# A change to a kernel

A Trainium2 kernel in Tile. Each change is traced through the code before it is run; then its result is given, and at the end why.

## The inputs

From the reference program:

~~~python
D_MODEL = 1024
BATCH = 1
SEQ = 512
DEPTH = 1
HEAD_DIM = 64
SWA_HEADS = 8
SWA_KV_HEADS = 2
SWA_GROUP = SWA_HEADS // SWA_KV_HEADS
WINDOW = 128
DIFF_HEADS = 4
DIFF_VDIM = 2 * HEAD_DIM
BLOCK = 128
D_FF = 2816
CONV_WIDTH = 3
RMS_EPS = 1e-6
NEG_INF = -1e30
SWA_Q = SWA_HEADS * HEAD_DIM
SWA_KV = SWA_KV_HEADS * HEAD_DIM
DIFF_QK = DIFF_HEADS * 2 * HEAD_DIM
DIFF_V = DIFF_HEADS * DIFF_VDIM
IN_COLS = SWA_Q + 2 * SWA_KV + 2 * DIFF_QK + DIFF_V + 2 * D_MODEL
kernel_name = "hybrid_swa_sink_diffattn_alibi_convffn_adaln"
_drawn_inputs = setup_inputs
def setup_inputs(seed: int = 0) -> dict:
    key = jax.random.key(seed)
    ks = jax.random.split(key, 20)
    nrm = lambda k, shape, s: jax.random.normal(k, shape, jnp.float32) * s
    D = D_MODEL
    return {
        "x": nrm(ks[0], (BATCH, SEQ, D), 1.0),
        "c": nrm(ks[1], (BATCH, D), 1.0),
        "w_ada": nrm(ks[2], (DEPTH, D, 6 * D), 0.5 * D ** -0.5),
        "b_ada": nrm(ks[3], (DEPTH, 6 * D), 0.02),
        "norm1_g": 1.0 + nrm(ks[4], (DEPTH, D), 0.02),
        "w_in": nrm(ks[5], (DEPTH, D, IN_COLS), D ** -0.5),
        "swa_sinks": nrm(ks[6], (DEPTH, SWA_HEADS), 1.0),
        "diff_lambda": nrm(ks[7], (DEPTH, 4, HEAD_DIM), 0.1),
        "diff_subln_g": 1.0 + nrm(ks[8], (DEPTH, DIFF_VDIM), 0.02),
        "w_branch_swa": nrm(ks[9], (DEPTH, SWA_Q, D), SWA_Q ** -0.5),
        "w_branch_diff": nrm(ks[10], (DEPTH, DIFF_V, D), DIFF_V ** -0.5),
        "w_out": nrm(ks[11], (DEPTH, D, D), D ** -0.5),
        "norm2_g": 1.0 + nrm(ks[12], (DEPTH, D), 0.02),
        "w_up": nrm(ks[13], (DEPTH, D, 2 * D_FF), D ** -0.5),
        "conv_w": nrm(ks[14], (DEPTH, CONV_WIDTH, D_FF), CONV_WIDTH ** -0.5),
        "conv_b": nrm(ks[15], (DEPTH, D_FF), 0.02),
        "w_down": nrm(ks[16], (DEPTH, D_FF, D), D_FF ** -0.5),
        "final_g": 1.0 + nrm(ks[17], (D,), 0.02),
    }
def setup_inputs(seed=0):
    import zlib
    import numpy as np
    out = dict(_drawn_inputs(seed))
    spreads = {}
    factors = {'norm1_g': 8.0,
     'swa_sinks': 100.505,
     'diff_lambda': 3.973,
     'diff_subln_g': 27.309,
     'norm2_g': 8.0,
     'conv_b': 22.233,
     'final_g': 24.826}
    for name, (base, spread) in spreads.items():
        noise = np.random.default_rng([zlib.crc32(name.encode()), seed]).standard_normal(out[name].shape)
        drawn = base * np.exp(spread * noise) if base else spread * noise
        out[name] = __import__('jax').numpy.asarray(drawn.astype(out[name].dtype))
    for name, factor in factors.items():
        out[name] = (out[name] * factor).astype(out[name].dtype)
    return out
~~~

## The kernel

This version passes the check below. Parts that the changes do not touch are left out, as marked.

~~~python
from contextlib import ExitStack
import concourse.bass as bass
import concourse.tile as tile
from concourse import mybir
from concourse.masks import make_identity
from concourse._compat import with_exitstack
F32 = mybir.dt.float32
F32R = mybir.dt.float32r
AF = mybir.ActivationFunctionType
ALU = mybir.AluOpType
PSUM = bass.MemoryType.PSUM
P = 128
D = 1024
S = 512
KT = D // P
NT = S // P
DFF = 2816
FT = DFF // P
EPS = 1e-6
NEG = -1e30
LAM_INIT = 0.2
SWA_PAIRS = 4
DIFF_HEADS = 4
WB = 3
HP = 100000
ST = 6
ADA_LAG = 1
ADA_EVERY = 8
ADA_START = 4
V_LAG = 13
STAT_LAG = 10
# ... lines 32 to 38 stand in the diff
COL_KA = 512
COL_VA = 640
COL_QD = 768
COL_KD = 1280
COL_VD = 1792
COL_GA = 2304
COL_GD = 3328
@with_exitstack
def kernel_body(
    ctx: ExitStack,
    tc: tile.TileContext,
    x: bass.AP,
    c: bass.AP,
    w_ada: bass.AP,
    b_ada: bass.AP,
    norm1_g: bass.AP,
    w_in: bass.AP,
    swa_sinks: bass.AP,
    diff_lambda: bass.AP,
    diff_subln_g: bass.AP,
    w_branch_swa: bass.AP,
    w_branch_diff: bass.AP,
    w_out: bass.AP,
    norm2_g: bass.AP,
    w_up: bass.AP,
    conv_w: bass.AP,
    conv_b: bass.AP,
    w_down: bass.AP,
    final_g: bass.AP,
    out: bass.AP,
):
    nc = tc.nc
    xd, wada, win, wout, wup, wdown = x[0], w_ada[0], w_in[0], w_out[0], w_up[0], w_down[0]
    wba, wbd, od = w_branch_swa[0], w_branch_diff[0], out[0]
    def pool(name, bufs=1, space=None, stack=ctx):
        kw = {} if space is None else {"space": space}
        return stack.enter_context(tc.tile_pool(name=name, bufs=bufs, reuse_waits="tile", **kw))
    cpool = pool("const")
    big = pool("big")
    wp = pool("w")
    ps = pool("ps", space=PSUM)
    def bank(tag, bufs, shape, name, dt=F32):
# ... lines 81 to 85 left out
    def tbank(name, shape=(P, S)):
        return bank("t", 2, list(shape), name)
    def vbank(name):
        return bank("v", 1, [P, S], name)
    def raw_tile(shape, name):
        return wp.tile(shape, F32, tag="raw", bufs=4, name=name)
    def split_pair(raw, shape, name):
        hi = wp.tile(shape, F32R, tag="whi", bufs=WB, name=name + "_h")
        lo = wp.tile(shape, F32R, tag="wlo", bufs=WB, name=name + "_l")
        split(hi, lo, raw)
        return hi, lo
    def split(hi, lo, src):
        nc.scalar.copy(hi, src)
        nc.vector.tensor_sub(lo, src, hi.bitcast(F32))
    def mm3(o, lh, ll, rh, rl, start, stop):
        nc.tensor.matmul(o, lh, rh, start=start, stop=False)
        nc.tensor.matmul(o, lh, rl, start=False, stop=False)
        nc.tensor.matmul(o, ll, rh, start=False, stop=stop)
    def mm3_rows(groups):
        for a, b, start, stop in ((0, 0, True, False), (0, 1, False, False), (1, 0, False, True)):
            for o, lhs, rhs in groups:
                nc.tensor.matmul(o, lhs[a], rhs[b], start=start, stop=stop)
    ident = cpool.tile([P, P], F32, name="ident")
    make_identity(nc, ident)
    ones = cpool.tile([P, P], F32, name="ones")
    nc.gpsimd.memset(ones, 1.0)
    warm = cpool.tile([P, 1], F32, name="warm")
    nc.vector.memset(warm, 0.0)
    nc.scalar.activation(warm, warm, AF.Exp)
    onesr = cpool.tile([P, P], F32R, name="onesr")
# ... lines 116 to 134 stand in the diff
    nc.scalar.dma_start(rows[16:24, :], norm1_g[0].rearrange("(a p) -> a p", p=P))
    nc.scalar.dma_start(rows[24:25, :], diff_subln_g)
# ... lines 137 to 144 stand in the diff
            nc.vector.tensor_scalar(ms, ssq, 1.0 / d, EPS, ALU.mult, ALU.add)
        else:
            nc.vector.scalar_tensor_tensor(ms, ssq, 1.0 / d, plus, ALU.mult, ALU.add)
        r0 = wpool.tile([P, n], F32, tag="rs_c", bufs=3, name="r0")
        nc.gpsimd.tensor_tensor(r0, ms, mhalf[:, :n], ALU.pow)
        return ms, r0
    def rstd_end(dst, ms, r0, n, wpool):
        t = wpool.tile([P, n], F32, tag="rs_b", bufs=3, name="rt")
        if n == 1:
            nc.vector.scalar_tensor_tensor(t, r0, r0, ms, ALU.mult, ALU.mult)
        else:
            nc.vector.tensor_mul(t, r0, r0)
            nc.vector.tensor_mul(t, t, ms)
        nc.vector.scalar_tensor_tensor(dst, t, -3.0, r0, ALU.add, ALU.mult)
    def rstd_m2(dst, ssq, n, d, wpool, plus=None):
        rstd_end(dst, *rstd_start(ssq, n, d, wpool, plus), n, wpool)
    def parts_of(n):
        a = big.tile([P, 6, S], F32R, tag=f"h{n}A", name=f"hT{n}A")
        b = big.tile([P, 2, S], F32R, tag=f"h{n}B", name=f"hT{n}B")
        return [a[:, k] for k in range(6)] + [b[:, k] for k in range(2)]
    hTh, hTl = parts_of("h"), parts_of("l")
    p1 = ExitStack()
    pp = pool("p1", stack=p1)
# ... lines 168 to 191 stand in the diff
    )
    nc.sync.dma_start(crow[0:66, :], conv_w[0].rearrange("t (a p) -> (t a) p", p=P))
# ... lines 194 to 245 stand in the diff
            a.rearrange(f, **n)
            for a, f, n in (
                (w0[k][:, 0:512], "p (a i d) -> p i a d", dict(a=2, i=4)),
                (wh[:, 0:512], "p (i a d) -> p i a d", dict(i=4, a=2)),
                (wl[:, 0:512], "p (i a d) -> p i a d", dict(i=4, a=2)),
            )
        ]
    def split_hi(k):
        pl, nb = (wp, WB) if k % 2 == 0 else (pp, 2)
        wh = pl.tile([P, 768], F32R, tag="whi", bufs=nb, name=f"w0h{k}")
        wl = pl.tile([P, 768], F32R, tag="wlo", bufs=nb, name=f"w0l{k}")
        wts[k] = (wh, wl)
        rq, wq, lq = w0_views(k)
        nc.scalar.copy(wq, rq)
        nc.scalar.copy(wh[:, 512:768], w0[k][:, 512:768])
    def split_lo(k, part):
        wh, wl = wts[k]
        if part == 0:
            rq, wq, lq = w0_views(k)
            nc.vector.tensor_tensor(lq, rq, wq.bitcast(F32), ALU.subtract)
        else:
            nc.vector.tensor_sub(wl[:, 512:768], w0[k][:, 512:768], wh[:, 512:768].bitcast(F32))
    hfs, pts = {}, {}
    def h_turn(k):
        pts[k] = tbank(f"xt{k}")
        for t in range(NT):
            nc.tensor.transpose(pts[k][:, t * P : (t + 1) * P], xn[:, t, k * P : (k + 1) * P], ident)
    def h_tile(k):
        hf = pp.tile([P, S], F32, tag="hf", bufs=2, name=f"hf{k}")
        for dst in (hTh[k], hf):
            nc.scalar.activation(dst, pts[k], AF.Identity, bias=mods[k][:, 1:2], scale=mods[k][:, 0:1])
        hfs[k] = hf
    def h_low(k):
        nc.vector.tensor_sub(hTl[k], hfs[k], hTh[k].bitcast(F32))
# ... lines 280 to 295 stand in the diff
        sq = pp.tile([P, D], F32, tag="sq", bufs=1, name=f"sq{t}")
        ss = pp.tile([P, 1], F32, tag="ss", bufs=4, name=f"ss{t}")
# ... lines 298 to 332 stand in the diff
        if nxt:
# ... lines 334 to 364 stand in the diff
            nc.scalar.copy(hi, src)
            nc.vector.tensor_sub(lo, src, hi.bitcast(F32))
        else:
            nc.scalar.activation(hi, src, AF.Copy, scale=scale)
            nc.vector.scalar_tensor_tensor(lo, src, scale, hi.bitcast(F32), ALU.mult, ALU.subtract)
    for i in range(4):
        evac(qa[:, i, 0], qa[:, i, 1], acc6[i], qsc[:, i : i + 1])
# ... lines 372 to 378 stand in the diff
    pv3 = pv.rearrange("p (t d) -> p t d", t=NT)
    for a, cc in ((0, 0), (64, 192)):
        evac(va[:, 0, :, cc : cc + 64], va[:, 1, :, cc : cc + 64], pv3[:, :, a : a + 64])
    pcv = tbank("pcv", (P, 88))
    nc.tensor.transpose(pcv, crow, ident[:88, :88])
    cv = cpool.tile([P, P], F32, name="cv")
    nc.vector.tensor_copy(cv[:, :88], pcv)
    lp = cpool.tile([P, 2, 64], F32, name="lp")
    ls = cpool.tile([P, 2], F32, name="ls")
    nlam = cpool.tile([P, 1], F32, name="nlam")
    nc.vector.tensor_mul(lp, lamv[:, 0:4:2], lamv[:, 1:4:2])
    nc.vector.reduce_sum(ls, lp, axis=mybir.AxisListType.X)
    nc.scalar.activation(ls, ls, AF.Exp)
    nc.vector.tensor_sub(nlam, ls[:, 1:2], ls[:, 0:1])
    nc.vector.tensor_scalar_add(nlam, nlam, -LAM_INIT)
    nsink = cpool.tile([P, 8], F32, name="nsink")
    nc.vector.tensor_scalar_mul(nsink, sink, -1.0)
    def load_cols(src, col, name):
        r = raw_tile([P, KT, P], name)
        nc.sync.dma_start(r, src[:, col : col + P].rearrange("(a p) n -> p a n", p=P))
        return split_pair(r, [P, KT, P], name)
    def proj(o, wts, rh, rl, sl=slice(0, S)):
        wh, wl = wts
        for k in range(KT):
            mm3(o[:, sl], wh[:, k], wl[:, k], rh[:, k, sl], rl[:, k, sl], k == 0, k == KT - 1)
    man = ExitStack()
    man.enter_context(tc.manual_schedule(engines={nc.tensor.engine}))
    units, loaded, later = [], [], []
    current, tick = [], [0]
    def prefetch():
        while units and len(loaded) < 2:
            load, run = units.pop(0)
            loaded.append((load(), run))
    def fill(n):
        for _ in range(n):
            if not current:
                prefetch()
                if loaded:
                    wts, run = loaded.pop(0)
                    current.append(run(wts))
# ... lines 419 to 432 left out
    def after(n, fn):
        later.append([n, fn])
    def steps(o, wts, rhs, nk, k0=0, cl=slice(0, P)):
        wh, wl = wts
# ... lines 437 to 443 left out
    def swa_scores(i, n0):
        if n0 == 0:
            c = pairs[i] = Pair()
            c.mx, c.nm, c.lsum, c.es = (
                ap.tile([P, 2, NT], F32, tag=t, bufs=2, name=f"{t}{i}") for t in ("mx", "nm", "lsum", "es")
            )
            c.sb = [ap.tile([P, 2, P], F32, tag="st0", bufs=2, name=f"st{i}_0")]
            c.sb += [ap.tile([P, 2, 256], F32, tag="st", bufs=ST, name=f"st{i}_{n}") for n in range(1, NT)]
# ... lines 452 to 454 left out
        for n in (n0, n0 + 1):
            w = P if n == 0 else 2 * P
            k0 = max(0, n - 1) * P
            qs, ks = slice(n * P, (n + 1) * P), slice(k0, k0 + w)
# ... lines 459 to 466 left out
        for n in (n0, n0 + 1):
            w = P if n == 0 else 2 * P
            for j in range(2):
                with tc.high_priority(offset=HP):
                    nc.vector.tensor_tensor_reduce(
                        c.sb[n][:, j, :w], sps[j][:, n - n0, :w], dsw[:, 256 - w : 256], 1.0, -3e38, ALU.add, ALU.max,
                        c.mx[:, j, n : n + 1],
                    )
    def swa_softmax(i):
        with tc.high_priority(offset=HP):
            c = pairs[i]
            for j in range(2):
                h = i + 4 * j
                slope = 2.0 ** -(h + 1)
                nc.vector.tensor_scalar(c.nm[:, j], c.mx[:, j], -slope, nsink[:, h : h + 1], ALU.mult, ALU.min)
                nc.scalar.activation(c.es[:, j], c.nm[:, j], AF.Exp, bias=sink[:, h : h + 1])
                for n in range(NT):
                    w = P if n == 0 else 2 * P
                    nc.scalar.activation(
                        c.sb[n][:, j, :w], c.sb[n][:, j, :w], AF.Exp, bias=c.nm[:, j, n : n + 1], scale=slope,
# ... lines 487 to 490 left out
                for n in range(NT):
                    w = P if n == 0 else 2 * P
                    nc.vector.tensor_scalar_mul(c.sb[n][:, j, :w], c.sb[n][:, j, :w], c.lsum[:, j, n : n + 1])
    def swa_transpose(i, j):
# ... lines 495 to 497 left out
        for b in range(2):
            wb = 512 if b == 0 else 384
            tp = tbank(f"tp{i}_{j}_{b}")
            for m in range(wb // P):
                kb, n = 2 * b + m // 2, 2 * b + m // 2 + m % 2
                off = (kb - max(0, n - 1)) * P
                nc.tensor.transpose(tp[:, m * P : (m + 1) * P], c.sb[n][:, j, off : off + P], ident)
            with tc.high_priority(offset=HP):
                evac(ph[:, b * 512 : b * 512 + wb], pl[:, b * 512 : b * 512 + wb], tp[:, :wb])
        c.pT.append((ph, pl))
    def swa_values(i):
        o = vbank(f"oa{i}")
        for j in range(2):
            ph, pl = pairs[i].pT[j]
            vs = slice(P * j, P * j + P)
            for kb in (0, 2, 1, 3):
                w = P if kb == 3 else 2 * P
                mm3(
                    o[:, kb * P : kb * P + w],
                    va[:, 0, kb, vs], va[:, 1, kb, vs],
# ... lines 518 to 522 left out
    def add_head(h):
        def q(wts):
            t = heads[h] = ap.tile([P, 6, S], F32R, tag="qkv", bufs=2, name=f"qkv{h}")
            o = fbank(f"pq{h}")
            yield from steps(o, wts, hT, KT)
            evac(t[:, 0], t[:, 1], o, 2.0 ** (2 * h - 1))
        def k(wts):
            t = heads[h]
            o = fbank(f"pk{h}")
            yield from steps(o, wts, hT, KT)
            evac(t[:, 2], t[:, 3], o)
        def v(wts):
            t = heads[h]
            o = fbank(f"pw{h}")
            yield from steps(o, wts, hT, KT)
            vT = ap.tile([P, S], F32, tag="tmp", bufs=2, name=f"vT{h}")
            nc.scalar.copy(vT, o)
            def turn():
                pv = tbank(f"pv{h}")
                for m in range(NT):
                    nc.tensor.transpose(pv[:, m * P : (m + 1) * P], vT[:, m * P : (m + 1) * P], ident)
                evac(t[:, 4], t[:, 5], pv)
            after(V_LAG, turn)
        for run, col in ((q, COL_QD), (k, COL_KD), (v, COL_VD)):
            units.append((lambda col=col: load_cols(win, col + h * P, f"w{col}_{h}"), run))
    AW = 384
    def diff_scores(*ss):
        ops = []
        for s in ss:
            h, n = divmod(s, NT)
# ... lines 553 to 565 left out
            ops.append((s, sps, w))
        for s, sps, w in ops:
            h, n = divmod(s, NT)
            mx = ap.tile([P, 2], F32, tag="dmx", bufs=3, name=f"dmx{h}_{n}")
            pm = []
            for m in range(2):
                st = ap.tile([P, w], F32, tag="st", bufs=ST, name=f"sd{h}_{n}_{m}")
                with tc.high_priority(offset=HP):
                    nc.vector.tensor_tensor_reduce(
                        st, sps[m], ddf[:, 512 - w : 512], 1.0, -3e38, ALU.add, ALU.max, mx[:, m : m + 1]
                    )
                pm.append(st)
            scored[s] = mx, pm
    def diff_softmax(s):
        with tc.high_priority(offset=HP):
            h, n = divmod(s, NT)
# ... lines 582 to 585 left out
            for m in range(2):
                nc.scalar.activation(
                    pm[m], pm[m], AF.Exp, bias=mx[:, m : m + 1], scale=slope, accum_out=lsum[:, m : m + 1]
# ... lines 589 to 592 left out
            nc.vector.scalar_tensor_tensor(pm[0], pm[0], lsum[:, 0:1], pm[1], ALU.mult, ALU.add)
            probs[s] = pm[0]
    def diff_transpose(s):
        h, n = divmod(s, NT)
        if n == 0:
            aTs[h] = [ap.tile([P, 1664], F32R, tag=g, bufs=2, name=f"{g}{h}") for g in ("aTh", "aTl")]
        tp = tbank(f"td{h}_{n}")
        for k in range(n + 1):
            nc.tensor.transpose(tp[:, k * P : (k + 1) * P], probs[s][:, k * P : (k + 1) * P], ident)
        hi, lo = (a.rearrange("p (b q) -> p b q", q=P)[:, n : 4 * n + 1 : 3] for a in aTs[h])
        with tc.high_priority(offset=HP):
            evac(hi, lo, tp[:, : (n + 1) * P].rearrange("p (k q) -> p k q", q=P))
    def diff_values(h):
        t, (aTh, aTl) = heads[h], aTs[h]
        o = vbank(f"od{h}")
        for k in range(NT):
            q0 = k * P
            mm3(
                o[:, q0:], t[:, 4, k * P : (k + 1) * P], t[:, 5, k * P : (k + 1) * P],
                aTh[:, k * AW + q0 : k * AW + 512], aTl[:, k * AW + q0 : k * AW + 512],
                k == 0, k == NT - 1,
# ... lines 614 to 617 left out
        nc.scalar.activation(of, o, AF.Copy, scale=sublnc)
        def stats():
            pss = tbank(f"pss{h}", (P, NT))
            for n in range(NT):
                nc.tensor.matmul(pss[:, n : n + 1], sq[:, n * P : (n + 1) * P], ones[:, 0:1], start=True, stop=True)
            rs = ap.tile([P, NT], F32, tag="drs", bufs=2, name=f"drs{h}")
            rstd_m2(rs, pss, NT, P, ap)
            def spread():
                rb = tbank(f"rb{h}")
                for n in range(NT):
                    nc.tensor.transpose(rb[:, n * P : (n + 1) * P], rs[:, n : n + 1].to_broadcast([P, P]), ident)
# ... lines 629 to 632 left out
    mod_rows = tc.dram_tile([4, D], F32, name="mod_rows")
    def ada_rows():
        for idx in range(4):
            for hf in range(2):
                c0 = (2 + idx) * D + hf * S
                ac = big.tile([P, S], F32, tag="sq2", name=f"arow{idx}{hf}")
                for k in range(0, KT, 2):
                    r = raw_tile([P, 2, S], f"ra{idx}{hf}_{k}")
                    nc.sync.dma_start(r, wada[k * P : (k + 2) * P, c0 : c0 + S].rearrange("(a p) n -> p a n", p=P))
                    with tc.high_priority(offset=HP // 2):
                        for a in range(2):
                            cc = cs[:, k + a : k + a + 1]
                            if k + a == 0:
                                nc.vector.tensor_scalar_mul(ac, r[:, a], cc)
                            else:
                                nc.vector.scalar_tensor_tensor(ac, r[:, a], cc, ac, ALU.mult, ALU.add)
                    yield
                ah = big.tile([P, S], F32R, tag="g2b0", name=f"arh{idx}{hf}")
                al = big.tile([P, S], F32R, tag="g2b1", name=f"arl{idx}{hf}")
                split(ah, al, ac)
                after(ADA_LAG, lambda idx=idx, hf=hf, ac=ac, ah=ah, al=al: ada_spread(idx, hf, ac, ah, al))
    def ada_spread(idx, hf, ac, ah, al):
        pr = tbank(f"pr{idx}{hf}")
        nc.tensor.matmul(pr, onesr, ah, start=True, stop=False)
        nc.tensor.matmul(pr, onesr, al, start=False, stop=True)
        row = ac[0:1, :]
        nc.scalar.copy(row, pr[0:1, :])
        nc.gpsimd.dma_start(mod_rows[idx : idx + 1, hf * S : (hf + 1) * S], row)
    pair_w = {}
    def add_gate_a(j):
        def gate(wts):
            o = fbank(f"pga{j}")
            yield from steps(o, wts, hT, KT)
            nc.scalar.activation(ta[:, j], o, AF.Tanh, scale=0.5)
        def load():
            if j % 2 == 0:
                r = raw_tile([P, 4, 2 * P], f"wba{j}")
# ... lines 670 to 676 left out
        def branch(wts):
            o = fbank(f"pA{j}")
            rhs = [[outa[b][:, k] for k in range(4)] for b in range(2)]
            yield from steps(o, wts, rhs, 4, cl=slice(j % 2 * P, j % 2 * P + P))
            nc.vector.scalar_tensor_tensor(ta[:, j], ta[:, j], 1.0, o, ALU.add, ALU.mult)
        units.append((lambda: load_cols(win, COL_GA + j * P, f"wga{j}"), gate))
        units.append((load, branch))
# ... lines 684 to 693 left out
    for i in range(SWA_PAIRS):
        more = i + 1 < SWA_PAIRS
        if more:
# ... lines 697 to 701 left out
        if more:
            swa_scores(i + 1, 2)
        fill(SWA_FILL[5])
        if more:
# ... lines 706 to 711 left out
    outd = [big.tile([P, 4, S], F32R, tag=f"kv{x}", name=f"outd{x}") for x in "AB"]
    ta = big.tile([P, KT, S], F32, tag="qa", name="ta")
# ... lines 714 to 719 left out
    for s in range(4 * DIFF_HEADS):
        h, n = divmod(s, NT)
# ... lines 722 to 727 left out
        nxt = {0: (), 1: (s + 1,), 2: (s + 1,), 3: (s + 1, s + 2)}[n] if s < 15 else ()
        if nxt:
            diff_scores(*nxt)
        fill(DIFF_FILL[2])
        diff_transpose(s)
        for z in nxt:
# ... lines 734 to 737 left out
    for j in range(4, KT):
# ... lines 739 to 750 left out
    mgh, mgl = ([mg[k // 2][b][:, k % 2] for k in range(KT)] for b in range(2))
    tdall = gpart(2, [P, 3, S], "tdall")
    tds = {}
    def add_gate_d(j):
        def gate(wts):
            o = fbank(f"pgd{j}")
            yield from steps(o, wts, hT, KT)
            tds[j] = tdall[:, j % 3]
            nc.scalar.activation(tds[j], o, AF.Tanh, scale=0.5)
        units.append((lambda: load_cols(win, COL_GD + j * P, f"wgd{j}"), gate))
    def add_merge(j):
        def load():
            if j % 2 == 0:
                r = raw_tile([P, 4, 2 * P], f"wbd{j}")
# ... lines 765 to 770 left out
        def branch(wts):
            o = sbank(f"pB{j}")
            rhs = [[outd[b][:, k] for k in range(4)] for b in range(2)]
            yield from steps(o, wts, rhs, 4, cl=slice(j % 2 * P, j % 2 * P + P))
            td = tds[j]
            nc.vector.scalar_tensor_tensor(td, td, 1.0, o, ALU.add, ALU.mult)
            nc.vector.tensor_add(td, td, ta[:, j])
            split(mgh[j], mgl[j], td)
        units.append((load, branch))
    for j in range(KT):
# ... lines 781 to 783 left out
    add_merge(KT - 1)
# ... lines 785 to 790 left out
    man.close()
    def brow(dst, src):
        nc.gpsimd.dma_start(dst, src.partition_broadcast(P))
    TAIL = 3
    xnp = [gpart(i, [P, 2, D], f"xn{i}") for i in range(2)]
    g1b = gpart(4, [P, D], "g1b")
    g1bias = xnp[0][:, 0]
    brow(g1b, mod_rows[0])
    brow(g1bias, b_ada[0, 2 * D : 3 * D])
# ... lines 800 to 803 left out
    nc.gpsimd.dma_start(m2[16:32, :], b_ada[0, 3 * D : 5 * D].rearrange("(a p) -> a p", p=P))
    nc.gpsimd.dma_start(m2[32:40, :], norm2_g[0].rearrange("(a p) -> a p", p=P))
    pm2 = tbank("pm2", (P, 40))
    nc.tensor.transpose(pm2, m2, ident[:40, :40])
# ... lines 808 to 811 left out
    nc.vector.scalar_tensor_tensor(a2c, a2c, 1.0, c2[:, 32:40], ALU.add, ALU.mult)
    nc.vector.tensor_scalar_mul(a2c, a2c, -0.5)
    x1 = big.tile([P, NT, D], F32, tag="qa", name="x1")
    for t in range(NT):
        nc.sync.dma_start(x1[:, t], xd[t * P : (t + 1) * P, :])
    def eight(name):
        return [
            [tbank(name + "0"), tbank(name + "1")],
# ... lines 820 to 823 left out
    def load_rows(src, k, name, gate):
        r = raw_tile([P, D], name)
        nc.sync.dma_start(r, src[k * P : (k + 1) * P, :])
        nc.vector.tensor_mul(r, r, gate)
        return split_pair(r, [P, D], name)
    def tok_proj(acc, lh, ll, wts, nk, done, half_done=None):
        def step(k, t, hfs=(0, 1)):
            wh, wl = wts[k]
            a = lh(k)[:, t * P : (t + 1) * P]
            b = ll(k)[:, t * P : (t + 1) * P]
            for hf in hfs:
                sl = slice(hf * S, (hf + 1) * S)
                nc.tensor.matmul(acc[t][hf], a, wh[:, sl], start=k == 0, stop=False)
                nc.tensor.matmul(acc[t][hf], a, wl[:, sl], start=False, stop=False)
            for hf in hfs:
                sl = slice(hf * S, (hf + 1) * S)
                nc.tensor.matmul(acc[t][hf], b, wh[:, sl], start=False, stop=k == nk - 1)
        for k in range(nk - TAIL):
            for t in range(NT):
                step(k, t)
        for t in range(NT):
            for hfs in ((0,), (1,)) if t == NT - 1 else ((0, 1),):
# ... lines 846 to 850 left out
    bh = big.tile([P, 3, 4, 256], F32R, tag="hhA", name="bh")
    bl = big.tile([P, 3, 4, 256], F32R, tag="hlA", name="bl")
    braw = {}
    oacc = eight("oc")
    wo = [load_rows(wout, k, f"wo{k}", g1b) for k in range(KT)]
    def add_and_stat(acc, dst, x, wpool, name):
        ss = []
        for hf in range(2):
            sl = slice(hf * S, (hf + 1) * S)
# ... lines 860 to 863 left out
            if hf == 0:
                nc.vector.tensor_scalar(s1, s1, 1.0 / D, EPS, ALU.mult, ALU.add)
            ss.append(s1)
        rs = wpool.tile([P, 1], F32, tag="rs2", bufs=4, name=f"rs{name}")
        rstd_m2(rs, ss[1], 1, D, wpool, plus=ss[0])
        return rs
    NPR, H = FT // 2, S // 2
# ... lines 871 to 874 left out
    early_w = [
        big.tile([P, 2, 4, 256], F32R, tag=g, name=f"early{i}") for i, g in enumerate(("kvA", "kvB", "outh", "outl"))
    ]
    W, R = {}, {}
    def load_raw(dst, blocks):
        nc.sync.dma_start(dst, upblock(*blocks[0]))
        for blk in blocks[1:]:
            nc.gpsimd.dma_start(dst, upblock(*blk), accum_op=ALU.add)
# ... lines 883 to 885 left out
    def load_a(J, h):
        R[J, "a1%d" % (h + 1)] = load_raw(raw_tile([P, 4, 256], f"wa{J}_{h}"), [(J, 0, h)])
# ... lines 888 to 893 left out
    SRC = dict(p1="a11", m5="s1", m6="s1", p2="a12", m7="s3", p3="s1", p4="a22")
    def sum_w(J, name):
        src = R[J, SRC[name]]
        nc.vector.tensor_add(src, src, R[J, "a11" if name == "m6" else "a12"])
    def cast_w(J, name):
        W[J, name] = [
            wp.tile([P, 4, 256], F32R, tag=g, bufs=WB, name=f"{name}_{J}_{g}") for g in ("whi", "wlo")
        ]
        nc.scalar.copy(W[J, name][0], R[J, SRC[name]])
    def low_w(J, name):
        hi, lo = W[J, name]
        nc.vector.tensor_sub(lo, R[J, SRC[name]], hi.bitcast(F32))
# ... lines 906 to 921 left out
    for i, name in enumerate(("p1", "p2")):
        prep(0, name, (early_w[i][:, 0], early_w[i][:, 1]))
        W[1, name] = early_w[2 + i][:, 0], early_w[2 + i][:, 1]
    tt = [
        big.tile([P, 2, 4, 256], F32R, tag=g, name=f"t{i + 1}") for i, g in enumerate(("kvA", "kvB", "outh", "outl"))
    ]
    b11, b21 = (big.tile([P, 4, 256], F32, tag=f"h{g}B", name=f"braw{n}") for g, n in (("h", "11"), ("l", "21")))
# ... lines 929 to 946 left out
    def mul_slot(J, name, us=(0, 1)):
# ... lines 948 to 950 left out
        for u in us:
            cu = slice(u * P, (u + 1) * P)
            for k in range(4):
                for x, (w, b) in enumerate(((wh, bh_), (wh, bl_), (wl, bh_))):
# ... lines 955 to 958 left out
    def conv_bias(J, u):
        j = 2 * J + u
        nc.scalar.activation(grow(j), av[J][:, u], AF.Identity, bias=cv[:, 66 + j : 67 + j], scale=cv[:, 44 + j : 45 + j])
    def conv_taps(J, u):
        j, a, cc = 2 * J + u, av[J][:, u], grow(2 * J + u)
        nc.vector.scalar_tensor_tensor(cc[:, 1:], a[:, : S - 1], cv[:, 22 + j : 23 + j], cc[:, 1:], ALU.mult, ALU.add)
        nc.vector.scalar_tensor_tensor(cc[:, 2:], a[:, : S - 2], cv[:, j : j + 1], cc[:, 2:], ALU.mult, ALU.add)
# ... lines 966 to 971 left out
    def behind(J, name):
        o = [] if name == "c22" else psum(J, name)
        g2 = g22[:, J % 2] if name in ("m5", "m7", "c22") else None
        if name == "p1":
            av[J] = big.tile([P, 2, S], F32, tag=("hhB", "hlB")[J % 2], name=f"a{J}")
        a = av[J]
        lo, hi = slice(0, H), slice(H, S)
        for u in range(2):
            cc = grow(2 * J + u)
            if name == "p1":
                nc.scalar.copy(a[:, u, lo], o[u])
            elif name == "m5":
                nc.scalar.copy(g2[:, u], o[u])
            elif name == "m6":
                nc.scalar.copy(a[:, u, hi], o[u])
            elif name == "p2":
                nc.vector.tensor_add(a[:, u, lo], a[:, u, lo], o[u])
            elif name == "m7":
                nc.vector.scalar_tensor_tensor(g2[:, u], g2[:, u], -1.0, o[u], ALU.mult, ALU.subtract)
            elif name == "p3":
                nc.vector.tensor_add(a[:, u, hi], a[:, u, hi], o[u])
            elif name == "p4":
                nc.vector.scalar_tensor_tensor(cc[:, lo], o[u], -1.0, cc[:, lo], ALU.mult, ALU.mult)
            elif name == "c22":
                nc.vector.tensor_mul(cc[:, hi], cc[:, hi], g2[:, u])
        if name == "p4":
            nc.vector.tensor_sub(grow(2 * J)[:, hi], grow(2 * J + 1)[:, hi], grow(2 * J)[:, hi])
    def out_step(t, k, hfs=(0, 1)):
        wh, wl = wo[k]
        a, b = (m[k][:, t * P : (t + 1) * P] for m in (mgh, mgl))
        for hf in hfs:
            sl = slice(hf * S, (hf + 1) * S)
            nc.tensor.matmul(oacc[t][hf], a, wh[:, sl], start=k == 0, stop=False)
            nc.tensor.matmul(oacc[t][hf], a, wl[:, sl], start=False, stop=False)
        for hf in hfs:
            sl = slice(hf * S, (hf + 1) * S)
            nc.tensor.matmul(oacc[t][hf], b, wh[:, sl], start=False, stop=k == KT - 1)
    ssq, r2, xns = {}, {}, {}
    def add_x(t, hf):
        sl = slice(hf * S, (hf + 1) * S)
        nc.vector.tensor_add(x1[:, t, sl], x1[:, t, sl], oacc[t][hf])
    def square2(t, hfs=(0, 1)):
        for hf in hfs:
            sq = big.tile([P, S], F32, tag="sq2", name=f"sqo{t}{hf}")
            ssq[t, hf] = bp.tile([P, 1], F32, tag="ss2", bufs=8, name=f"sso{t}{hf}")
            nc.scalar.activation(sq, x1[:, t, hf * S : (hf + 1) * S], AF.Square, accum_out=ssq[t, hf])
    def norm_a(t):
        nc.vector.tensor_scalar(ssq[t, 0], ssq[t, 0], 1.0 / D, EPS, ALU.mult, ALU.add)
        r2[t] = rstd_start(ssq[t, 1], 1, D, bp, plus=ssq[t, 0])
# ... lines 1021 to 1027 left out
    def norm_halves(t, rs):
        nc.vector.tensor_scalar_mul(xns[t][:, :S], x1[:, t, :S], rs)
        nc.scalar.activation(xns[t][:, S:], x1[:, t, S:], AF.Copy, scale=rs)
    def turn2(t, g):
        tp = tbank(f"th{t}_{g}", (P, 2, 256))
        for kk in range(2):
            for u in range(2):
                nc.tensor.transpose(
                    tp[:, kk, u * P : (u + 1) * P], xns[t + u][:, (2 * g + kk) * P : (2 * g + kk + 1) * P], ident
                )
        return tp
    def mod_one(dst, tp, g, kk, on_vector=False):
        k = 2 * g + kk
        if on_vector:
            nc.vector.tensor_scalar(dst[:, kk], tp[:, kk], a2c[:, k : k + 1], s2c[:, k : k + 1], ALU.mult, ALU.add)
        else:
            nc.scalar.activation(dst[:, kk], tp[:, kk], AF.Identity, bias=s2c[:, k : k + 1], scale=a2c[:, k : k + 1])
    def ks(g):
        return slice(2 * (g % 2), 2 * (g % 2) + 2)
    def early(g, part):
        src = (b11, b21)[g // 2][:, ks(g)]
        hi, lo = bh[:, g // 2, ks(g)], bl[:, g // 2, ks(g)]
        if part == "act":
            mod_one(src, tps[g], g, 0)
        elif part == "vec":
            mod_one(src, tps[g], g, 1, True)
        elif part == "hi":
            nc.scalar.copy(hi, src)
        else:
            nc.vector.tensor_sub(lo, src, hi.bitcast(F32))
    def hi_t(i, src, q=slice(0, 4)):
        nc.scalar.copy(tt[i][:, 0, q], src[:, q])
    def lo_t(i, src, q=slice(0, 4)):
        nc.vector.tensor_sub(tt[i][:, 1, q], src[:, q], tt[i][:, 0, q].bitcast(F32))
    for k in range(KT - TAIL):
        for t in range(NT):
            out_step(t, k)
    last = range(KT - TAIL, KT)
    man = ExitStack()
    man.enter_context(tc.manual_schedule(engines={nc.vector.engine, nc.scalar.engine, nc.tensor.engine, nc.gpsimd.engine}))
    V, q0, q1 = nc.vector, ks(0), ks(1)
    def hi_early(i):
        nc.scalar.copy(W[1, f"p{i}"][0], R[1, f"a1{i}"])
    def lo_early(i, q):
        hi, lo = W[1, f"p{i}"]
        V.tensor_sub(lo[:, q], R[1, f"a1{i}"][:, q], hi[:, q].bitcast(F32))
    hi_early(1)
    lo_early(1, slice(0, 4))
# ... lines 1076 to 1107 left out
    early(0, "hi")
    early(1, "act")
    early(1, "hi")
    norm_a(2)
    early(0, "lo")
    add_x(3, 0)
    early(1, "lo")
# ... lines 1115 to 1123 left out
    for g in (2, 3):
        early(g, "act")
        early(g, "hi")
    norm_halves(2, norm_b(2))
    norm_halves(3, norm_b(3))
    early(2, "lo")
    early(3, "lo")
# ... lines 1131 to 1142 left out
    g2b = [big.tile([P, S], F32, tag=f"g2b{hf}", name=f"g2b{hf}") for hf in range(2)]
    fgb = bp.tile([P, D], F32, tag="fgb", name="fgbr")
# ... lines 1145 to 1149 left out
    for g in (0, 1):
        for kk in range(2):
            mod_one(b12[:, ks(g)], tps[g], g, kk)
# ... lines 1153 to 1157 left out
    bV += [tbank("up6"), tbank("up7")]
# ... lines 1159 to 1163 left out
    for kk in range(2):
        mod_one(b22[:, q0], tps[2], 2, kk)
    hi_t(0, t1n, q1)
    for kk in range(2):
        mod_one(b22[:, q1], tps[3], 3, kk)
# ... lines 1169 to 1172 left out
    for q in (q0, q1):
        V.scalar_tensor_tensor(t1n[:, q], t1n[:, q], -1.0, b22[:, q], ALU.mult, ALU.subtract)
        hi_t(1, t1n, q)
    behind(0, "p1")
    nc.scalar.copy(bh[:, 2], b22)
# ... lines 1178 to 1189 left out
    V.scalar_tensor_tensor(b21, t1n, -1.0, b21, ALU.mult, ALU.subtract)
# ... lines 1191 to 1258 left out
    man.close()
# ... lines 1260 to 1267 left out
    for i, (J, name) in enumerate(slots):
# ... lines 1269 to 1366 left out
    def after_pass(name):
# ... lines 1368 to 1381 left out
        elif name == "m7":
# ... lines 1383 to 1386 left out
            for u in two:
                def add(u=u):
# ... lines 1389 to 1396 left out
        elif name == "p3":
# ... lines 1398 to 1401 left out
            for u in two:
                def add(u=u):
# ... lines 1404 to 1408 left out
        elif name == "p2":
            for u in two:
                yield lambda u=u: V.tensor_mul(m1[:, u], dX[u], gate(0))
            for u in two:
                def add(u=u):
# ... lines 1414 to 1437 left out
    def last_rows(todo):
        man = ExitStack()
# ... lines 1440 to 1474 left out
    def prepare(i, g):
        name, _, w_of, a_of, add, extra = passes[i]
# ... lines 1477 to 1527 left out
def kernel(**inputs):
# ... lines 1529 to 1533 left out
    for name in _INS:
        a = _np.ascontiguousarray(inputs[name])
        arrays[f"in_{name}_dram"] = a
        args.append(nc.dram_tensor(f"in_{name}_dram", a.shape, mybir.dt.from_np(a.dtype), kind="ExternalInput").ap())
    for i, (shape, dtype) in enumerate(_OUTS):
        dt = mybir.dt.from_np(_np.dtype(dtype))
        args.append(nc.dram_tensor(f"out_{i}_dram", shape, dt, kind="ExternalOutput").ap())
# ... lines 1541 to 1544 left out
~~~

## The check

Each version is built for the chip and then run in the instruction-level simulator with its race detector on. The run must end, and the outputs must be finite and agree with the reference within bounds. A version can fail by a data race, a semaphore race, a deadlock, NaN or inf, wrong values, a read of memory that it has not written, or a refusal by the build. The simulator fills memory that was never written with NaN and refuses most reads of bytes that still belong to an earlier tile. Tile gives a tile its slot at its first write; tiles of one tag take their slots in the order in which the code first writes them, while other ready work may be reordered; a deadlock over slots is found when the kernel is built. The race detector takes semaphore waits and drains, with what follows from them, as order. Queue order serves between TensorE's matmuls and transposes, except in the row-tile case below; on another engine it does not order a compute instruction's write after an earlier compute instruction's read, whatever the distance. It also counts as data races, when nothing orders them, two engines on one PSUM bank and 32-partition quadrant, reads included; two matmuls from different row tiles of one tiling mode into one bank and quadrant; and two Pool instructions in which different Q7 cores both read or both write the same 16 partitions, the cores being counted from each operand's start partition. A wait on an engine's compute instruction covers its earlier compute instructions. Most reads of SBUF or PSUM bytes last written under another tensor's name are refused, padding included.

## Change 1, to the kernel above

~~~diff
--- before.py
+++ after.py
@@ -32,7 +32,6 @@
 NORM_LAG = 16
 SWA_FILL = (4, 2, 3, 2, 2, 2, 2, 3)
 DIFF_FILL = (3, 2, 4, 2)
-WARM = 14
 GROUPS = ((0,), (1,), (2,), (3,), (4,), (5,), (6,), (7,))
 AC_CUT = 7
 MOD_AT = 2
@@ -116,19 +115,8 @@
     nc.vector.tensor_copy(onesr, ones)
     mhalf = cpool.tile([P, 4], F32, name="mhalf")
     nc.gpsimd.memset(mhalf, -0.5)
-    qsc = cpool.tile([P, 4], F32, name="qsc")
-    for i in range(4):
-        nc.gpsimd.memset(qsc[0:64, i : i + 1], 2.0 ** (i - 2))
-        nc.gpsimd.memset(qsc[64:128, i : i + 1], 2.0 ** (i + 2))
-    dsw = cpool.tile([P, 256], F32, name="dsw")
-    nc.gpsimd.iota(dsw, [[1, 256]], base=-128, channel_multiplier=-1, allow_small_or_imprecise_dtypes=True)
-    nc.gpsimd.affine_select(dsw, dsw, [[-1, 256]], ALU.is_ge, NEG, base=128, channel_multiplier=1)
-    nc.gpsimd.affine_select(dsw, dsw, [[1, 256]], ALU.is_gt, NEG, base=0, channel_multiplier=-1)
-    ddf = cpool.tile([P, 512], F32, name="ddf")
-    nc.gpsimd.iota(ddf, [[1, 512]], base=-384, channel_multiplier=-1, allow_small_or_imprecise_dtypes=True)
-    nc.gpsimd.affine_select(ddf, ddf, [[-1, 512]], ALU.is_ge, NEG, base=384, channel_multiplier=1)
     crow8 = cpool.tile([8, P], F32, name="crow8")
-    nc.sync.dma_start(crow8, c.rearrange("o (a p) -> (o a) p", p=P))
+    nc.scalar.dma_start(crow8, c.rearrange("o (a p) -> (o a) p", p=P))
     NR = 16 + 8 + 1
     rows = cpool.tile([NR, P], F32, name="rows")
     nc.scalar.dma_start(rows[0:16, :], b_ada[0, 0 : 2 * D].rearrange("(a p) -> a p", p=P))
@@ -137,8 +125,6 @@
     crow = cpool.tile([88, P], F32, name="crow")
     sink = cpool.tile([P, 8], F32, name="sink")
     lamv = cpool.tile([P, 4, 64], F32, name="lamv")
-    pc8 = tbank("pc8", (P, 8))
-    nc.tensor.transpose(pc8, crow8, ident[:8, :8])
     def rstd_start(ssq, n, d, wpool, plus=None):
         ms = wpool.tile([P, n], F32, tag="rs_a", bufs=3, name="ms")
         if plus is None:
@@ -168,24 +154,36 @@
     xn = pp.tile([P, NT, D], F32, name="xn")
     groups = GROUPS
     adaw, w0 = {}, {}
-    def load_ada(g):
+    def load_ada(g, cuts=(0, KT)):
         k, m = g[0], len(g)
-        aw = pp.tile([P, 2, KT, m * P], F32, tag="adaw", bufs=2, name=f"adaw{k}")
-        for j, base in ((0, D), (1, 0)):
-            nc.sync.dma_start(
-                aw[:, j], wada[:, base + k * P : base + (k + m) * P].rearrange("(a p) n -> p a n", p=P)
-            )
-        adaw[k] = aw
-    load_ada(groups[0])
+        aw = adaw[k] = pp.tile([P, 2, KT, m * P], F32, tag="adaw", bufs=4, name=f"adaw{k}")
+        for lo, hi in zip(cuts, cuts[1:]):
+            for j in range(2):
+                load_ada_part(aw, j, k, m, lo, hi)
+    def load_ada_part(aw, j, k, m, lo, hi):
+        base = (D, 0)[j]
+        src = wada[lo * P : hi * P, base + k * P : base + (k + m) * P].rearrange("(a p) n -> p a n", p=P)
+        nc.sync.dma_start(aw[:, j, lo:hi], src)
+    def load_x(t, cuts=(0, D)):
+        for lo, hi in zip(cuts, cuts[1:]):
+            nc.sync.dma_start(xn[:, t, lo:hi], xd[t * P : (t + 1) * P, lo:hi])
+    def load_w0(k, cuts=(0, 768)):
+        if k not in w0:
+            w0[k] = raw_tile([P, 768], f"w0_{k}")
+        for lo, hi in zip(cuts, cuts[1:]):
+            nc.sync.dma_start(w0[k][:, lo:hi], win[k * P : (k + 1) * P, lo:hi])
+    adaw[0] = pp.tile([P, 2, KT, P], F32, tag="adaw", bufs=4, name="adaw0")
     for t in range(NT):
-        nc.sync.dma_start(xn[:, t], xd[t * P : (t + 1) * P, :])
-    for g in groups:
-        if g[0]:
-            load_ada(g)
-        for k in g:
-            r = raw_tile([P, 768], f"w0_{k}")
-            nc.sync.dma_start(r, win[k * P : (k + 1) * P, 0:768])
-            w0[k] = r
+        load_x(t)
+    for lo in (0, 4):
+        load_ada_part(adaw[0], 0, 0, 1, lo, lo + 4)
+    for lo, hi in ((0, 4), (4, 6), (6, 8)):
+        load_ada_part(adaw[0], 1, 0, 1, lo, hi)
+    load_w0(0, (512, 768))
+    load_w0(0, (0, 512))
+    for g in groups[1:]:
+        load_ada(g, (0, 4, 8) if g[0] == 1 else (0, 8))
+        load_w0(g[0])
     nc.sync.dma_start(sink, swa_sinks[0].partition_broadcast(P))
     nc.sync.dma_start(
         lamv.rearrange("p a b -> p (a b)"), diff_lambda[0].rearrange("a b -> (a b)").partition_broadcast(P)
@@ -194,52 +192,56 @@
     nc.sync.dma_start(crow[66:88, :], conv_b[0].rearrange("(a p) -> a p", p=P))
     acc6 = [fbank("a0"), fbank("a1"), sbank("a2"), sbank("a3"), sbank("a4"), vbank("a5")]
     man = ExitStack()
-    man.enter_context(tc.manual_schedule(engines={nc.vector.engine, nc.scalar.engine, nc.tensor.engine}))
+    man.enter_context(tc.manual_schedule(engines={nc.vector.engine, nc.scalar.engine, nc.tensor.engine, nc.gpsimd.engine}))
+    def keep_warm(n):
+        for i in range(n):
+            nc.tensor.matmul(acc6[5][:, :P], ones, ones, start=True, stop=True)
+    keep_warm(4)
+    pc8 = tbank("pc8", (P, 8))
+    nc.tensor.transpose(pc8, crow8, ident[:8, :8])
     cs = cpool.tile([P, 8], F32, name="cs")
     nc.scalar.activation(cs, pc8, AF.Exp, scale=-1.0)
     nc.vector.tensor_scalar_add(cs, cs, 1.0)
     nc.vector.reciprocal(cs, cs)
     nc.vector.tensor_mul(cs, cs, pc8)
-    pc = tbank("pc", (P, NR))
-    nc.tensor.transpose(pc, rows, ident[:NR, :NR])
-    cols = cpool.tile([P, NR], F32, name="cols")
-    nc.vector.tensor_copy(cols, pc)
-    bsh, bsc1, n1g, sublnc = cols[:, 0:8], cols[:, 8:16], cols[:, 16:24], cols[:, 24:25]
-    nc.vector.tensor_scalar_add(bsc1, bsc1, 1.0)
-    nc.vector.tensor_scalar_mul(n1g, n1g, -0.5)
-    nc.vector.tensor_scalar_mul(sublnc, sublnc, -0.5 * (1.0 - LAM_INIT))
     ac, mods, wts = {}, {}, {}
     def ac_ops(gi, lo, hi):
         g = groups[gi]
         if lo == 0:
             ac[gi] = [pp.tile([P, 2, len(g) * P], F32, tag=f"ac{b}", bufs=2, name=f"ac{gi}_{b}") for b in range(2)]
         aw = adaw[g[0]]
+        js = slice(0, 2)
+        for kk in range(lo, min(hi, KT - direct(gi))):
+            a = ac[gi][kk % 2][:, js]
+            if kk < 2:
+                nc.vector.tensor_scalar_mul(a, aw[:, js, kk], cs[:, kk : kk + 1])
+            else:
+                nc.vector.scalar_tensor_tensor(a, aw[:, js, kk], cs[:, kk : kk + 1], a, ALU.mult, ALU.add)
+        if hi == KT:
+            nc.vector.tensor_add(ac[gi][0][:, js], ac[gi][0][:, js], ac[gi][1][:, js])
+    def direct(gi):
+        return 4 if gi == 1 else 0
+    NB = 48
+    def mod_mm(o, aw, j, lo, hi, start):
         for kk in range(lo, hi):
-            a = ac[gi][kk % 2]
-            if kk < 2:
-                nc.vector.tensor_scalar_mul(a, aw[:, :, kk], cs[:, kk : kk + 1])
-            else:
-                nc.vector.scalar_tensor_tensor(a, aw[:, :, kk], cs[:, kk : kk + 1], a, ALU.mult, ALU.add)
-        if hi == KT:
-            nc.vector.tensor_add(ac[gi][0], ac[gi][0], ac[gi][1])
-    def reduce_mod(gi):
-        pas = []
-        for i, k in enumerate(groups[gi]):
-            pa = tbank(f"pa{k}", (P, 2))
-            for j in range(2):
-                nc.tensor.matmul(
-                    pa[:, j : j + 1], ac[gi][0][:, j, i * P : (i + 1) * P], ones[:, 0:1], start=True, stop=True
-                )
-            pas.append(pa)
-        return pas
-    def finish_mod(gi, pas):
-        for k, pa in zip(groups[gi], pas):
-            m = pp.tile([P, 16], F32, tag="mod", bufs=3, name=f"mod{k}")
-            nc.vector.scalar_tensor_tensor(
-                m[:, 0:1], pa[:, 0:1], bsc1[:, k : k + 1], n1g[:, k : k + 1], ALU.add, ALU.mult
+            nc.tensor.matmul(
+                o, aw[:, j, kk], cs[:, kk : kk + 1].to_broadcast([P, NB]),
+                start=start and kk == lo, stop=kk == KT - 1,
             )
-            nc.vector.tensor_add(m[:, 1:2], pa[:, 1:2], bsh[:, k : k + 1])
-            mods[k] = m
+    def pa_bank(k):
+        return tbank(f"pa{k}", (P, 2, NB))
+    def reduce_one(o, gi, j):
+        more = direct(gi)
+        nc.tensor.matmul(o, ac[gi][0][:, j], ones[:, 0:NB], start=True, stop=not more)
+        mod_mm(o, adaw[gi], j, KT - more, KT, False)
+    def finish_one(k, o, j):
+        if k not in mods:
+            mods[k] = pp.tile([P, 16], F32, tag="mod", bufs=3, name=f"mod{k}")
+        m = mods[k]
+        if j == 0:
+            nc.scalar.activation(m[:, 0:1], o[:, 0:1], AF.Identity, bias=cb[:, k : k + 1], scale=n1g[:, k : k + 1])
+        else:
+            nc.scalar.activation(m[:, 1:2], o[:, 0:1], AF.Identity, bias=bsh[:, k : k + 1])
     def w0_views(k):
         wh, wl = wts[k]
         return [
@@ -280,16 +282,11 @@
     def mm_k(k, part):
         wh, wl = wts[k]
         lhs, rhs = ((wh, hTh), (wl, hTh), (wh, hTl))[part]
-        for i in range(6):
+        for i in (4, 5, 0, 1, 2, 3) if k == 0 else range(6):
             nc.tensor.matmul(
                 acc6[i], lhs[:, i * P : (i + 1) * P], rhs[k],
                 start=k == 0 and part == 0, stop=k == KT - 1 and part == 2,
             )
-    def keep_warm(n):
-        for i in range(n):
-            nc.tensor.matmul(acc6[5][:, :P], ident, ones, start=True, stop=True)
-    keep_warm(WARM)
-    ac_ops(0, 0, KT)
     rst = pp.tile([P, NT], F32, name="rst")
     half = [None] * NT
     def stat(t):
@@ -298,35 +295,64 @@
         nc.scalar.activation(sq, xn[:, t], AF.Square, accum_out=ss)
         half[t] = rstd_start(ss, 1, D, pp)
     HEAD = 256
+    def scale_x(t):
+        nc.scalar.activation(xn[:, t, HEAD:], xn[:, t, HEAD:], AF.Copy, scale=rst[:, t : t + 1])
     def normalise(t):
         rstd_end(rst[:, t : t + 1], *half[t], 1, pp)
         nc.vector.tensor_scalar_mul(xn[:, t, :HEAD], xn[:, t, :HEAD], rst[:, t : t + 1])
+    keep_warm(8)
     pts[0] = tbank("xt0")
     def turn(t):
         nc.tensor.transpose(pts[0][:, t * P : (t + 1) * P], xn[:, t, 0:P], ident)
-    for t in range(NT):
-        stat(t)
-        if t:
-            normalise(t - 1)
-            turn(t - 1)
-            keep_warm(3)
-        if t == 1:
-            finish_mod(0, reduce_mod(0))
-    split_hi(0)
-    normalise(NT - 1)
-    turn(NT - 1)
+    stat(0)
+    stat(1)
+    normalise(0)
+    turn(0)
+    keep_warm(4)
+    stat(2)
+    normalise(1)
+    turn(1)
+    pc = acc6[4][:, :NR]
+    nc.tensor.transpose(pc, rows, ident[:NR, :NR])
+    keep_warm(4)
+    stat(3)
+    normalise(2)
+    cols = cpool.tile([P, NR], F32, name="cols")
+    nc.vector.tensor_copy(cols, pc)
+    bsh, bsc1, n1g, sublnc = cols[:, 0:8], cols[:, 8:16], cols[:, 16:24], cols[:, 24:25]
+    nc.vector.tensor_scalar_add(bsc1, bsc1, 1.0)
+    nc.vector.tensor_scalar_mul(n1g, n1g, -0.5)
+    nc.vector.tensor_scalar_mul(sublnc, sublnc, -0.5 * (1.0 - LAM_INIT))
+    cb = cpool.tile([P, 8], F32, name="cb")
+    nc.vector.tensor_mul(cb, bsc1, n1g)
+    mod_mm(acc6[3][:, 0:NB], adaw[0], 0, 0, 4, True)
+    turn(2)
+    mod_mm(acc6[3][:, 0:NB], adaw[0], 0, 4, 8, False)
+    scale_x(0)
+    scale_x(1)
+    keep_warm(2)
+    normalise(3)
+    turn(3)
+    keep_warm(1)
+    mod_mm(acc6[2][:, 0:NB], adaw[0], 1, 0, 4, True)
+    mod_mm(acc6[2][:, 0:NB], adaw[0], 1, 4, 6, False)
+    mod_mm(acc6[2][:, 0:NB], adaw[0], 1, 6, 8, False)
+    wts[0] = tuple(wp.tile([P, 768], F32R, tag=f"w{b}", bufs=WB, name=f"w0{b}0") for b in ("hi", "lo"))
+    finish_one(0, acc6[3][:, 0:NB], 0)
+    finish_one(0, acc6[2][:, 0:NB], 1)
+    rq, wq, lq = w0_views(0)
+    nc.vector.tensor_copy(wq, rq)
+    split_lo(0, 1)
     h_tile(0)
     split_lo(0, 0)
-    split_lo(0, 1)
-    def scale_x(t):
-        nc.scalar.activation(xn[:, t, HEAD:], xn[:, t, HEAD:], AF.Copy, scale=rst[:, t : t + 1])
+    scale_x(2)
+    scale_x(3)
+    h_turn(1)
+    keep_warm(2)
     for gi, g in enumerate(groups):
         nxt = groups[gi + 1] if gi + 1 < len(groups) else ()
         for k in nxt:
             split_hi(k)
-        if gi == 0:
-            for t in range(NT):
-                scale_x(t)
         if nxt:
             ac_ops(gi + 1, 0, AC_CUT)
         h_low(g[0])
@@ -334,31 +360,41 @@
             ac_ops(gi + 1, AC_CUT, KT)
         for k in g:
             if k == g[0] and len(nxt) == 1:
-                h_turn(nxt[0])
+                if gi:
+                    h_turn(nxt[0])
             for part in range(3):
                 if part == MOD_AT and k == g[-1] and nxt:
-                    pas = reduce_mod(gi + 1)
+                    pa = pa_bank(nxt[0])
+                    for j in range(2):
+                        reduce_one(pa[:, j], gi + 1, j)
+                    for j in range(2):
+                        finish_one(nxt[0], pa[:, j], j)
                     split_lo(nxt[0], 0)
-                    finish_mod(gi + 1, pas)
                     split_lo(nxt[0], 1)
-                    for n in nxt[1:]:
-                        split_lo(n, 0)
-                        split_lo(n, 1)
-                    for n in nxt:
-                        if len(nxt) > 1:
-                            h_turn(n)
-                        h_tile(n)
+                    h_tile(nxt[0])
                 mm_k(k, part)
             if k == g[0]:
                 for n in g[1:]:
                     h_low(n)
+    qsc = cpool.tile([P, 4], F32, name="qsc")
+    for i in range(4):
+        nc.gpsimd.memset(qsc[0:64, i : i + 1], 2.0 ** (i - 2))
+        nc.gpsimd.memset(qsc[64:128, i : i + 1], 2.0 ** (i + 2))
+    dsw = cpool.tile([P, 256], F32, name="dsw")
+    nc.gpsimd.iota(dsw, [[1, 256]], base=-128, channel_multiplier=-1, allow_small_or_imprecise_dtypes=True)
+    nc.gpsimd.affine_select(dsw, dsw, [[-1, 256]], ALU.is_ge, NEG, base=128, channel_multiplier=1)
+    nc.gpsimd.affine_select(dsw, dsw, [[1, 256]], ALU.is_gt, NEG, base=0, channel_multiplier=-1)
+    ddf = cpool.tile([P, 512], F32, name="ddf")
+    nc.gpsimd.iota(ddf, [[1, 512]], base=-384, channel_multiplier=-1, allow_small_or_imprecise_dtypes=True)
+    nc.gpsimd.affine_select(ddf, ddf, [[-1, 512]], ALU.is_ge, NEG, base=384, channel_multiplier=1)
+    va = big.tile([P, 2, 4, 2 * P], F32R, tag="kvB", name="va")
+    nc.gpsimd.memset(va.bitcast(F32), 0.0)
     man.close()
     p1.close()
     at = ExitStack()
     ap = pool("att", stack=at)
     qa = big.tile([P, 4, 2, S], F32R, tag="qa", name="qa")
     ka = big.tile([P, 2, S], F32R, tag="kvA", name="ka")
-    va = big.tile([P, 2, 4, 2 * P], F32R, tag="kvB", name="va")
     outa = [big.tile([P, 4, S], F32R, tag=f"out{g}", name=f"outa{g}") for g in "hl"]
     def evac(hi, lo, src, scale=None):
         if scale is None:
@@ -372,7 +408,6 @@
     evac(ka[:, 0], ka[:, 1], acc6[4])
     vT = ap.tile([P, S], F32, tag="tmp", bufs=2, name="vaT")
     nc.scalar.copy(vT, acc6[5])
-    nc.gpsimd.memset(va.bitcast(F32), 0.0)
     pv = tbank("pva")
     for t in range(NT):
         nc.tensor.transpose(pv[:, t * P : (t + 1) * P], vT[:, t * P : (t + 1) * P], ident)
~~~

### Trace

1. The diff, hunk by hunk.
 - `WARM` is dropped.
 - The Pool constants `qsc`, `dsw`, `ddf` leave the head, and `crow8` now loads on the ACT queue.
 - The `pc8` transpose leaves its old place.
 - `load_ada` becomes cuttable, tag `adaw` goes from 2 to 4 slots, and `load_x`, `load_w0` are new; `xn` loads ahead of `adaw0`.
 - The manual schedule gains Pool; `keep_warm` now uses `ones` and writes `acc6[5]`; `cols` moves later.
 - `ac_ops` skips `direct(gi)` rows; `mod_mm`, `reduce_one`, `finish_one` are new and write 48 columns per output.
 - `mm_k` uses order 4, 5, 0..3 at k = 0.
 - The stat/normalise/turn loop is unrolled; `pc` lives in `acc6[4]`, the first modulation sums in `acc6[3]` and `acc6[2]`; `split_hi(0)` is replaced by inline lines.
 - The main loop uses `pa_bank`; the constants and `va` with its memset come after it.

2. Loads. `adaw[0]` is filled by `load_ada_part` for j = 0 with rows 0:4 and 4:8, and for j = 1 with 0:4, 4:6, 6:8. All 8 k-slices of both halves are covered. `load_w0(0, (512, 768))` makes the raw tile and fills 512:768; `load_w0(0, (0, 512))` finds k in `w0` and fills the rest. For group 1 the cuts (0, 4, 8) give two pieces per j; for group 7, (0, 8) gives one. Base is D for j = 0 and 0 for j = 1, the old scale/shift order. Every raw byte is written.

3. Space. `adaw` is 2·8·128·4 = 8192 bytes per slot, so growth is 16384 bytes in a pool that closes before `att` opens. The printed p1 tags sum to 16384 (`xn`) + 32768 + 12288 (`whi`, `wlo`) + 4096 (`hf`) + 4096 (`sq`) + 4096 (`ac`) plus small ones, about 73 KiB. `att` prints about 68 KiB (`st` 12, `st0` 2, `tmp` 4, `qkv` 24, `aT` 26), with more tags in left-out lines. The full total cannot be formed, so nothing is concluded.

4. Direct matmuls for k = 0. Does splitting a group around `turn(2)` damage it? `mod_mm(acc6[3][:, 0:NB], adaw[0], 0, 0, 4, True)` starts at kk = 0; the second call runs kk = 4..7 with start False and stop at 7. `turn(2)` writes `pts[0]`, a `t` bank. The Trainium skill's PSUM page limits a start's clearing to its own 2 KiB bank and quadrants, so `acc6[3]` keeps its bits. `acc6[2]` runs 0:4, 4:6, 6:8 the same way. Closed.

5. Group 1. `direct(1)` = 4: `ac_ops(1, 0, 7)` runs kk = 0..3, `ac_ops(1, 7, 8)` runs an empty range and adds the two accumulators. `reduce_one` then starts with `ones` and accumulates kk = 4..7. Eight rows in all, none twice. For group 7, kk = 0..6 then 7, and no direct part. In `pa[:, 0]` and `pa[:, 1]`, which share a bank, the first group ends before the second one's start clears bits; data stay. Closed.

6. Modulation algebra. Formerly (pa + bsc1)·n1g; now Identity with scale `n1g` and bias `cb` = bsc1·n1g, which is equal. `cols` is copied from `pc` on Vector and adjusted before `cb`. `finish_one` comes later, and Tile orders ACT behind those Vector writes. `pc` in `acc6[4]` is read before `mm_k(0, 0)` overwrites it, a dependency that Tile also tracks.

7. Could the manual orders deadlock? PE: warm, `pc8`, warm, `turn(0)`, `turn(1)`, `pc`, `mod_mm`, `turn(2)`, `mod_mm`, `turn(3)`. Vector: `cs`, start 0, start 1, normalise 0, start 2, normalise 1, start 3, normalise 2, `cols`, `cb`, normalise 3. `turn(2)` needs normalise 2, which precedes `cols`; `cols` needs `pc`, which precedes `turn(2)` on PE. Pool runs the `pow` steps in the same order. No cycle appears in these lines.

8. The replaced `split_hi(0)`. The old routine wrote the high tile with two lines: `nc.scalar.copy(wq, rq)` for columns 0:512 and `nc.scalar.copy(wh[:, 512:768], w0[k][:, 512:768])` for the rest. The new lines allocate `wts[0]` as a fresh `whi`/`wlo` pair in `wp`, then run `nc.vector.tensor_copy(wq, rq)`. In `w0_views`, `wq` is `(wh[:, 0:512], "p (i a d) -> p i a d", ...)`: 512 columns, no more. Who writes `wh[:, 512:768]` for k = 0?

9. Following it. The next line is `split_lo(0, 1)`, whose else branch is `nc.vector.tensor_sub(wl[:, 512:768], w0[k][:, 512:768], wh[:, 512:768].bitcast(F32))`. It reads exactly the 256 unwritten columns, 1024 bytes per partition. The loop calls `split_hi(k)` only for `nxt`, so k = 1..7; never 0. No printed line between the allocation and this subtraction writes them, and the hunk is contiguous there. `split_lo(0, 0)` writes `wl[:, 0:512]` only. `w0[0][:, 512:768]` was loaded, but that is the raw tile, not `wh`.

10. Reach of it. `mm_k(0, 0)` takes `lhs[:, 512:640]` and `lhs[:, 640:768]` first (i = 4, 5), the swa key and value columns, so the unwritten bytes would also enter `acc6[4]` and `acc6[5]`. The tile is the first one of tag `whi` in `wp`, so no earlier tile filled the slot under this tag.

11. Remaining moves. `qsc`, `dsw`, `ddf` are written after the main loop and first read in `evac` and the score stages, later in program order and tracked. `va` is allocated before its memset and written again by `evac` afterwards. Both close.

12. Weighing. Steps 4 to 7 and 11 close; step 3 stays unresolved for want of a total. Steps 8 and 9 give a read of never-written bytes that no schedule avoids. The subtraction meets it before any matmul spreads NaN, so the forecast is a refused read of unwritten memory, with NaN spread only as its consequence.

Verdict before the run: it reads memory that it has not written, or goes out of bounds (chance of passing: 3 in 100).

### Result

The version read memory that it had not written, or went out of bounds.

~~~text
RuntimeError: Attempt to read data for sbuf tensor w0hi0_266 (id: 61) accessed memory that's uninitialized
~~~

## Trying a fix

Steps 8 and 9 already found this. The message's `w0hi0_266` is the tile named `w0hi0`, the high half of `wts[0]`, whose columns 512:768 `split_lo(0, 1)` reads unwritten. A repair has to supply that copy before `split_lo(0, 1)`; Vector, which already makes the other copy, can do it.

~~~diff
--- before.py
+++ after.py
@@ -342,4 +342,5 @@
     finish_one(0, acc6[2][:, 0:NB], 1)
     rq, wq, lq = w0_views(0)
+    nc.vector.tensor_copy(wts[0][0][:, 512:768], w0[0][:, 512:768])
     nc.vector.tensor_copy(wq, rq)
     split_lo(0, 1)
~~~

The added copy writes the remaining 256 columns from a loaded raw tile, ahead of the subtraction and of `mm_k(0, 0)`, so all 768 columns of the high tile are written. It adds no tile, and the copy itself needs no cross-engine wait beyond the load of `w0[0]`, which `wq` needs as well. What remains open is the space total of step 3 and any fault in later code that the early stop hid; the build already passed, which speaks against the former. Chance of passing: 88 in 100.

The patched version passed the check.

The run confirms that with columns 512:768 written the check passes; the patched version was not run on a chip. The patch cures the fault, and adds one Vector copy where `split_hi(0)` used ACT, with no other line given up. "which `wq` needs as well" is false: `load_w0` is called twice, so the copy needs the piece 512:768, as `split_lo(0, 1)` does, and `wq` needs 0:512. The pass does not prove each hunk alone.

## Why change 1 failed

The deciding rule, that a version can fail by a read of memory that it has not written, comes from the stated check. Before the change the second copy in `split_hi(0)` protected `split_lo`. On a chip (not run) the high part would be leftover bytes. The low part is formed from the same bytes and would offset much of a small finite leftover, but NaN or large values would spoil the key and value columns.

The trace in hindsight. The forecast was right; steps 8 and 9 decided it. One detail of step 1 is false: `mod_mm` and `reduce_one` write 48 columns per output, but `finish_one` reads one column, `o[:, 0:1]`, and writes one column of `mods[k]`. Nothing later rests on it. Recounted: the listed p1 tags give 73728 bytes, and `adaw` grows by 16384.

The patched version keeps every line of the change. Its pass settles for the check the space total left open in step 3, which rested on left-out lines and concluded nothing, and bears out the closings of steps 4 to 7 and 11. The trace named no second fault, and the run showed none.

To carry over. When a helper call that fills one tile by several partial writes is replaced by inline lines, list the column ranges written before and after, and compare them with the ranges that the next reads take.
